# Branch A attention: the value stage of each head pair moved behind the next pair's score stage, with a deeper buffer for the probabilities

A Trainium2 kernel in Tile, reviewed for correctness before it was run.

## The reference

~~~python
import math
import jax, jax.numpy as jnp
from jax import lax
import numpy as np
D_MODEL = 1024
BATCH = 1
SEQ = 512
DEPTH = 1
GRID_W = 64
DILATED_GROUPS = ((128, 1), (512, 4), (2048, 16))
N_GROUPS_A = len(DILATED_GROUPS)
HEADS_PER_GROUP_A = 8
HEAD_DIM_A = 64
N_HEADS_A = N_GROUPS_A * HEADS_PER_GROUP_A
GROUP_WIDTH_A = HEADS_PER_GROUP_A * HEAD_DIM_A
A_QKV_WIDTH = 3 * N_HEADS_A * HEAD_DIM_A
BAND_BLK = 64
N_HEADS_B = 8
N_KV_B = 2
GQA_GROUP_B = N_HEADS_B // N_KV_B
HEAD_DIM_B = 128
B_Q_WIDTH = N_HEADS_B * HEAD_DIM_B
B_KV_WIDTH = N_KV_B * HEAD_DIM_B
ROPE_THETA = 10000.0
Q_BLOCK = 128
N_BRANCHES = 2
GATE_WIDTH = N_BRANCHES * D_MODEL
IN_WIDTH = A_QKV_WIDTH + B_Q_WIDTH + 2 * B_KV_WIDTH + GATE_WIDTH
N_BUCKETS = 32
MAX_DISTANCE = 1024
D_FF = 2816
EPS = 1e-6
NEG_INF = -1e30
kernel_name = 'hybrid_dilated_axial_gqa_macaron'
def rmsnorm(x, g):
    xf = x.astype(jnp.float32)
    y = xf * lax.rsqrt(jnp.mean(xf * xf, axis=-1, keepdims=True) + EPS)
    return (y * g.astype(jnp.float32)).astype(x.dtype)
def swiglu(x, w1, w3, w2):
    return (jax.nn.silu(x @ w1) * (x @ w3)) @ w2
def t5_bucket(rel):
    n = N_BUCKETS // 2
    max_exact = n // 2
    ret = jnp.where(rel > 0, n, 0)
    a = jnp.abs(rel)
    af = jnp.maximum(a, 1).astype(jnp.float32)
    large = max_exact + (jnp.log(af / max_exact) / math.log(MAX_DISTANCE / max_exact)
                         * (n - max_exact)).astype(jnp.int32)
    large = jnp.minimum(large, n - 1)
    return ret + jnp.where(a < max_exact, a, large)
def dilated_group_attention(q, k, v, bias_tab, dilation, half):
    B, S, H, hd = q.shape
    L = S // dilation
    nblk = -(-L // BAND_BLK)
    Lp = nblk * BAND_BLK
    def to_sub(a):
        a = a.reshape(B, L, dilation, H, hd).transpose(0, 2, 1, 3, 4)
        return jnp.pad(a, ((0, 0), (0, 0), (0, Lp - L), (0, 0), (0, 0)))
    def band(a):
        a = jnp.pad(a, ((0, 0), (0, 0), (BAND_BLK, BAND_BLK), (0, 0), (0, 0)))
        blocks = a.reshape(B, dilation, nblk + 2, BAND_BLK, H, hd)
        return jnp.concatenate([blocks[:, :, :-2], blocks[:, :, 1:-1], blocks[:, :, 2:]], axis=3)
    qs = to_sub(q).reshape(B, dilation, nblk, BAND_BLK, H, hd)
    kb = band(to_sub(k))
    vb = band(to_sub(v))
    scores = jnp.einsum('brnqhd,brnkhd->brnhqk', qs, kb,
                        preferred_element_type=jnp.float32) * (hd ** -0.5)
    qi = jnp.arange(BAND_BLK, dtype=jnp.int32)
    ki = jnp.arange(3 * BAND_BLK, dtype=jnp.int32) - BAND_BLK
    rel_steps = ki[None, :] - qi[:, None]
    key_m = jnp.arange(nblk, dtype=jnp.int32)[:, None] * BAND_BLK + ki[None, :]
    valid = ((jnp.abs(rel_steps) <= half)[None]
             & ((key_m >= 0) & (key_m < L))[:, None, :])
    bias = bias_tab[t5_bucket(rel_steps * dilation)].transpose(2, 0, 1)
    scores = scores + bias.astype(jnp.float32)
    scores = jnp.where(valid[None, None, :, None], scores, NEG_INF)
    lse = jax.nn.logsumexp(scores, axis=-1)
    p = jnp.exp(scores - lse[..., None])
    out = jnp.einsum('brnhqk,brnkhd->brnqhd', p.astype(v.dtype), vb)
    out = out.reshape(B, dilation, Lp, H, hd)[:, :, :L]
    out = out.transpose(0, 2, 1, 3, 4).reshape(B, S, H, hd)
    lse = lse.transpose(0, 1, 2, 4, 3).reshape(B, dilation, Lp, H)[:, :, :L]
    lse = lse.transpose(0, 2, 1, 3).reshape(B, S, H)
    return out, lse
def axial_rope_tables(rows):
    row = jnp.repeat(jnp.arange(rows, dtype=jnp.float32), GRID_W)
    col = jnp.tile(jnp.arange(GRID_W, dtype=jnp.float32), rows)
    n_freq = HEAD_DIM_B // 4
    freq = ROPE_THETA ** (-jnp.arange(n_freq, dtype=jnp.float32) / n_freq)
    ang = jnp.concatenate([row[:, None] * freq, col[:, None] * freq], axis=-1)
    return jnp.cos(ang), jnp.sin(ang)
def apply_rope(x, cos, sin):
    xf = x.astype(jnp.float32).reshape(*x.shape[:-1], x.shape[-1] // 2, 2)
    x0, x1 = xf[..., 0], xf[..., 1]
    c = cos[None, :, None, :]
    s = sin[None, :, None, :]
    out = jnp.stack([x0 * c - x1 * s, x0 * s + x1 * c], axis=-1)
    return out.reshape(x.shape).astype(x.dtype)
def gqa_axial_attention(q, k, v, q_norm, k_norm, cos, sin):
    B, S = q.shape[0], q.shape[1]
    q = apply_rope(rmsnorm(q, q_norm), cos, sin)
    k = apply_rope(rmsnorm(k, k_norm), cos, sin)
    scale = HEAD_DIM_B ** -0.5
    qblocks = q.reshape(B, S // Q_BLOCK, Q_BLOCK, N_KV_B, GQA_GROUP_B, HEAD_DIM_B).swapaxes(0, 1)
    def attn_block(qb):
        s = jnp.einsum('bqkgd,bskd->bkgqs', qb, k, preferred_element_type=jnp.float32) * scale
        p = jax.nn.softmax(s, axis=-1)
        return jnp.einsum('bkgqs,bskd->bqkgd', p.astype(v.dtype), v)
    ob = lax.map(attn_block, qblocks)
    return ob.swapaxes(0, 1).reshape(B, S, B_Q_WIDTH)
def hybrid_mixer(h, w_in, b_gate, q_norm, k_norm, rel_bias, w_branch_a, w_branch_b, w_out, cos, sin):
    B, S, D = h.shape
    proj = h @ w_in
    o1 = A_QKV_WIDTH
    o2 = o1 + B_Q_WIDTH
    o3 = o2 + B_KV_WIDTH
    o4 = o3 + B_KV_WIDTH
    pa, pq, pk, pv, pg = proj[..., :o1], proj[..., o1:o2], proj[..., o2:o3], proj[..., o3:o4], proj[..., o4:]
    a = pa.reshape(B, S, 3, N_GROUPS_A, HEADS_PER_GROUP_A, HEAD_DIM_A)
    bias_groups = rel_bias.reshape(N_BUCKETS, N_GROUPS_A, HEADS_PER_GROUP_A)
    outs, lses = [], []
    for g, (window, dil) in enumerate(DILATED_GROUPS):
        o, lse = dilated_group_attention(a[:, :, 0, g], a[:, :, 1, g], a[:, :, 2, g],
                                         bias_groups[:, g], dil, window // (2 * dil))
        outs.append(o)
        lses.append(lse)
    wgt = jax.nn.softmax(jnp.stack(lses, axis=0), axis=0)
    o_a = jnp.sum(wgt[..., None] * jnp.stack(outs, axis=0).astype(jnp.float32), axis=0)
    o_a = o_a.astype(h.dtype).reshape(B, S, GROUP_WIDTH_A)
    o_b = gqa_axial_attention(pq.reshape(B, S, N_HEADS_B, HEAD_DIM_B),
                              pk.reshape(B, S, N_KV_B, HEAD_DIM_B),
                              pv.reshape(B, S, N_KV_B, HEAD_DIM_B),
                              q_norm, k_norm, cos, sin)
    gates = jax.nn.sigmoid((pg + b_gate).reshape(B, S, N_BRANCHES, D))
    merged = gates[:, :, 0] * (o_a @ w_branch_a) + gates[:, :, 1] * (o_b @ w_branch_b)
    return merged @ w_out
def setup_inputs(seed: int = 0) -> dict:
    key = jax.random.key(seed)
    ks = jax.random.split(key, 24)
    f32 = jnp.float32
    def w(k, shape, fan_in):
        return jax.random.normal(k, shape, f32) * (fan_in ** -0.5)
    def gain(k, shape):
        return 1.0 + 0.05 * jax.random.normal(k, shape, f32)
    L, D = DEPTH, D_MODEL
    return {
        'x': jax.random.normal(ks[0], (BATCH, SEQ, D), f32),
        'ffn1_norm': gain(ks[1], (L, D)),
        'ffn1_w1': w(ks[2], (L, D, D_FF), D),
        'ffn1_w3': w(ks[3], (L, D, D_FF), D),
        'ffn1_w2': w(ks[4], (L, D_FF, D), D_FF),
        'mix_norm': gain(ks[5], (L, D)),
        'w_in': w(ks[6], (L, D, IN_WIDTH), D),
        'b_gate': 0.02 * jax.random.normal(ks[7], (L, GATE_WIDTH), f32),
        'q_norm': gain(ks[8], (L, HEAD_DIM_B)),
        'k_norm': gain(ks[9], (L, HEAD_DIM_B)),
        'rel_bias': 0.5 * jax.random.normal(ks[10], (N_BUCKETS, N_HEADS_A), f32),
        'w_branch_a': w(ks[11], (L, GROUP_WIDTH_A, D), GROUP_WIDTH_A),
        'w_branch_b': w(ks[12], (L, B_Q_WIDTH, D), B_Q_WIDTH),
        'w_out': w(ks[13], (L, D, D), D),
        'ffn2_norm': gain(ks[14], (L, D)),
        'ffn2_w1': w(ks[15], (L, D, D_FF), D),
        'ffn2_w3': w(ks[16], (L, D, D_FF), D),
        'ffn2_w2': w(ks[17], (L, D_FF, D), D_FF),
        'final_norm': gain(ks[18], (D,)),
    }
def reference(x, ffn1_norm, ffn1_w1, ffn1_w3, ffn1_w2, mix_norm, w_in, b_gate, q_norm, k_norm,
              rel_bias, w_branch_a, w_branch_b, w_out, ffn2_norm, ffn2_w1, ffn2_w3, ffn2_w2,
              final_norm):
    S = x.shape[1]
    rows = S // GRID_W
    cos, sin = axial_rope_tables(rows)
    for l in range(DEPTH):
        x = x + 0.5 * swiglu(rmsnorm(x, ffn1_norm[l]), ffn1_w1[l], ffn1_w3[l], ffn1_w2[l])
        h = rmsnorm(x, mix_norm[l])
        x = x + hybrid_mixer(h, w_in[l], b_gate[l], q_norm[l], k_norm[l], rel_bias,
                             w_branch_a[l], w_branch_b[l], w_out[l], cos, sin)
        x = x + 0.5 * swiglu(rmsnorm(x, ffn2_norm[l]), ffn2_w1[l], ffn2_w3[l], ffn2_w2[l])
    return rmsnorm(x, final_norm)
_drawn_inputs = setup_inputs
def setup_inputs(seed=0):
    import zlib
    import numpy as np
    out = dict(_drawn_inputs(seed))
    spreads = {}
    factors = {'mix_norm': 7.809, 'b_gate': 8.0, 'q_norm': 8.0, 'k_norm': 8.0, 'ffn2_norm': 2.898}
    for name, (base, spread) in spreads.items():
        noise = np.random.default_rng([zlib.crc32(name.encode()), seed]).standard_normal(out[name].shape)
        drawn = base * np.exp(spread * noise) if base else spread * noise
        out[name] = __import__('jax').numpy.asarray(drawn.astype(out[name].dtype))
    for name, factor in factors.items():
        out[name] = (out[name] * factor).astype(out[name].dtype)
    return out
~~~

## The kernel before

This version passed the check below.

~~~python
import math
from contextlib import ExitStack
import numpy as np
import concourse.bass as bass
import concourse.bacc as bacc
import concourse.tile as tile
from concourse import mybir
from concourse.bass_utils import run_bass_kernel_spmd
F32 = mybir.dt.float32
F32R = mybir.dt.float32r
AF = mybir.ActivationFunctionType
ALU = mybir.AluOpType
PSUM = bass.MemoryType.PSUM
DRAM = bass.MemoryType.DRAM
AHEAD = 2
GAP_X = 23
GAP_V = 4
GAP_S = 2
GAP_B = 1
LAG = 1
T = 512
D = 1024
NK = 8
FF = 2816
NF = 22
EPS = 1e-6
GRID_W = 64
N_BUCKETS = 32
MAX_DISTANCE = 1024
NEG = -1e30
V0, V1, V2 = 383, 255, 255
NV = V0 + V1 + V2
HD_A = 64
HD_B = 128
G_FFN1, G_MIX, G_FFN2, G_FIN, G_BG = 0, 8, 16, 24, 32
GP = 896
NP = GP + 1024
def tile_at(li):
    if li < 4:
        return 256 * li, (256 if li < 3 else 128), (0 if li < 3 else 64)
    return GP + 256 * (li - 4), 256, 256
def f32(t):
    return t.bitcast(F32)
class Layer:
    def __init__(self, ctx, tc, a):
        self.tc, self.nc, self.a = tc, tc.nc, a
        ctx.enter_context(tc.manual_schedule(engines={mybir.EngineType.PE}))
        pool = lambda n, **k: ctx.enter_context(tc.tile_pool(name=n, **k))
        self.dram = pool("dram", bufs=1, space=DRAM)
        self.cst = pool("cst", bufs=1)
        self.wp = pool("wp", bufs=3)
        self.tmp = pool("tmp", bufs=4)
        self.psm = pool("psm", bufs=4, space=PSUM)
        self.psa = pool("psa", bufs=4, space=PSUM)
        nc = self.nc
        c = self.cst
        self.x = [c.tile([128, T], F32, name=f"x{d}") for d in range(NK)]
        self.par = c.tile([128, 48], F32, name="par")
        nc.scalar.dma_start(self.par, a["par"])
        self.ident = c.tile([128, 128], F32, name="ident")
        self.ones = c.tile([128, 1], F32, name="ones")
        nc.vector.memset(self.ones, 1.0)
        self.mhalf = c.tile([128, 4], F32, name="mhalf")
        nc.vector.memset(self.mhalf, -0.5)
        nc.scalar.activation(self.ones, self.ones, AF.Copy)
        self.r = c.tile([128, 8], F32, name="r")
        self.R = c.tile([128, T], F32, name="R")
        self.acc = c.tile([128, T], F32, name="acc")
        self.open_h()
        self.gate_d = self.dram.tile([16, 128, T], F32, name="gate_d")
        self.items = ([("v", g) for g in range(3)] + [("qk", h) for h in range(4)] + [("g", j) for j in range(6)]
                      + [("b", 0), ("g", 6), ("g", 7), ("b", 1), ("b", 2)] + [("g", j) for j in range(8, 16)])
        span = {"v": ("wav", 4), "qk": ("waq", 6), "g": ("wg", 1), "b": ("wb", 4)}
        self.order = [("w13a", i) for i in range(2 * NF)] + [("w2a", i) for i in range(NF)]
        for kind, n in self.items:
            name, m = span[kind]
            self.order += [(name, m * n + i) for i in range(m)]
        self.order += [("wab", i) for i in range(12)] + [("wo", i) for i in range(8)]
        self.order += [("w13b", i) for i in range(2 * NF)] + [("w2b", i) for i in range(NF)]
        self.ready, self.used = [], 0
    def open_h(self):
        self.hctx = ExitStack()
        hp = self.hctx.enter_context(self.tc.tile_pool(name="hp", bufs=1, side="right", reuse_waits="tile"))
        self.hH = [hp.tile([128, T], F32R, name=f"hH{d}") for d in range(NK)]
        self.hL = [hp.tile([128, T], F32R, name=f"hL{d}") for d in range(NK)]
    def split(self, dst_pool, src, shape, tagH, tagL):
        nc = self.nc
        H = dst_pool.tile(shape, F32R, tag=tagH, name=tagH)
        L = dst_pool.tile(shape, F32R, tag=tagL, name=tagL)
        nc.scalar.copy(H, src)
        nc.vector.tensor_sub(L, src, f32(H))
        return H, L
    def prefetch(self):
        name, n = self.order[len(self.ready)]
        raw = self.wp.tile([128, 1024], F32, tag="wr", name="wr")
        self.nc.sync.dma_start(raw, self.a[name][n])
        self.ready.append(self.split(self.wp, raw, [128, 1024], "wh", "wl"))
    def weights(self, name, n):
        assert self.order[self.used] == (name, n), (self.order[self.used], name, n)
        while len(self.ready) < min(len(self.order), self.used + 1 + AHEAD):
            self.prefetch()
        self.used += 1
        return self.ready[self.used - 1]
    def mm3(self, out, lH, lL, rH, rL, start, stop):
        mm = self.nc.tensor.matmul
        mm(out, lH, rH, start=start, stop=False)
        mm(out, lH, rL, start=False, stop=False)
        mm(out, lL, rH, start=False, stop=stop)
    def bank(self):
        return self.psm.tile([128, T], F32, tag="mm", name="mm")
    def aux(self, name):
        return self.psa.tile([128, T], F32, tag="aux", name=name)
    def feat(self, name, n, done):
        ps = self.bank()
        H, L = self.weights(name, n)
        for k in range(NK):
            s = slice(128 * k, 128 * k + 128)
            self.mm3(ps, H[:, s], L[:, s], self.hH[k], self.hL[k], k == 0, k == NK - 1)
            if k == NK - 1:
                done(ps)
            yield
    def pair(self, name, done):
        ws = [self.weights(name, c) for c in range(2)]
        banks = [self.bank() for _ in ws]
        for k in range(NK):
            s = slice(128 * k, 128 * k + 128)
            for c, (H, L) in enumerate(ws):
                self.mm3(banks[c], H[:, s], L[:, s], self.hH[k], self.hL[k], k == 0, k == NK - 1)
                if k == NK - 1:
                    done[c](banks[c])
                yield
    def token(self, name, n, toks, done):
        banks = [self.bank() for _ in toks]
        for c in range(4):
            H, L = self.weights(name, n + c)
            for j, (b, tok) in enumerate(zip(banks, toks)):
                for kk in range(2):
                    k = 2 * c + kk
                    s = slice(512 * kk, 512 * kk + 512)
                    self.mm3(b, tok(self.hH[k]), tok(self.hL[k]), H[:, s], L[:, s], k == 0, k == NK - 1)
                    if k == NK - 1:
                        done(j, b)
                    yield
    def block(self, name, n):
        if n % 8 == 0:
            self.cur = self.weights(name, n // 8)
        s = slice(128 * (n % 8), 128 * (n % 8) + 128)
        return self.cur[0][:, s], self.cur[1][:, s]
    def blocks(self, name, rows):
        n = 0
        for pairs, done in rows:
            ps = self.bank()
            for k, pair in enumerate(pairs):
                self.mm3(ps, *self.block(name, n), *pair, k == 0, k == len(pairs) - 1)
                n += 1
            done(ps)
    @staticmethod
    def weave(main, fill):
        for n in main:
            for _ in range(n):
                next(fill, None)
    def norm_h(self, d, g):
        nc = self.nc
        gc = self.par[:, g + d:g + d + 1]
        nc.scalar.activation(self.hH[d], self.x[d], AF.Copy, scale=gc)
        nc.vector.scalar_tensor_tensor(self.hL[d], self.x[d], gc, f32(self.hH[d]), op0=ALU.mult, op1=ALU.subtract)
    def norm_sq(self, d):
        nc = self.nc
        if d == 0:
            nc.scalar.activation(self.acc, self.x[d], AF.Square)
        else:
            sq = self.tmp.tile([128, T], F32, tag="sq", name="sq", bufs=2)
            nc.scalar.activation(sq, self.x[d], AF.Square)
            eng = nc.vector if d >= NK - 2 else nc.gpsimd
            eng.tensor_add(self.acc, self.acc, sq)
    def rpow(self, dst, src, inv):
        nc = self.nc
        n = dst.shape[-1]
        ms = self.tmp.tile([128, 4], F32, tag="ms", name="ms")[:, :n]
        nc.vector.tensor_scalar(ms, src, inv, EPS, op0=ALU.mult, op1=ALU.add)
        nc.gpsimd.tensor_tensor(dst, ms, self.mhalf[:, :n], op=ALU.pow)
    def stat_r(self, parts=None, tiles=range(4)):
        ps = self.aux("stat")
        todo = [(src, i) for src in parts or [self.acc[:, :]] for i in tiles]
        for n, (src, i) in enumerate(todo):
            c = 128 * (i - tiles[0]) if src.shape[-1] < T else 128 * i
            self.nc.tensor.matmul(ps[:, i:i + 1], src[:, c:c + 128], self.ones, start=n == 0, stop=n == len(todo) - 1)
        s = slice(tiles[0], tiles[-1] + 1)
        self.rpow(self.r[:, s], ps[:, s], 1.0 / D)
    def stat_R(self, tiles=range(4)):
        nc = self.nc
        pr = self.aux("rb")
        for i in tiles:
            nc.tensor.transpose(pr[:, 128 * i:128 * i + 128], self.r[:, i:i + 1].to_broadcast([128, 128]), self.ident)
        s = slice(128 * tiles[0], 128 * tiles[-1] + 128)
        nc.scalar.copy(self.R[:, s], pr[:, s])
    def stat_p(self):
        nc = self.nc
        nc.vector.tensor_copy(self.Rp.rearrange("p (r m) -> p r m", r=4), self.R.rearrange("p (m r) -> p r m", r=4))
        pr = self.aux("rps")
        for r in range(4):
            nc.tensor.transpose(pr[:, r:r + 1], self.Rp[0:1, 128 * r:128 * r + 128], self.ident[0:1, 0:1])
        nc.vector.tensor_copy(self.r[:, 4:8], pr[:, 0:4])
    def ffn(self, s, gnext, hooks, out=None):
        nc, tc = self.nc, self.tc
        with tc.tile_pool(name="g", bufs=1, reuse_waits="tile") as gp:
            g, t = [], {}
            def done1(ps):
                t[1] = self.tmp.tile([128, T], F32, tag="t", name="t1")
                nc.vector.tensor_mul(t[1], ps, self.R)
                nc.scalar.activation(t[1], t[1], AF.Silu)
            def done3(ps):
                t3 = self.tmp.tile([128, T], F32, tag="t", name="t3")
                nc.vector.tensor_mul(t3, ps, self.R)
                self.pin = nc.gpsimd.tensor_mul(t3, t[1], t3)
                g.append(self.split(gp, t3, [128, T], f"gH{len(g)}", f"gL{len(g)}"))
            held = []
            def later(fn):
                return lambda ps: fn(ps) if held is None else held.append((fn, ps))
            def up():
                if s == "a":
                    yield from self.pair("w13a", (later(done1), later(done3)))
                for f in range(s == "a", NF):
                    yield from self.feat("w13" + s, 2 * f, later(done1))
                    yield from self.feat("w13" + s, 2 * f + 1, later(done3))
            def down(d, ps):
                nc.vector.scalar_tensor_tensor(self.x[d], ps, 0.5, self.x[d], op0=ALU.mult, op1=ALU.add)
                if out is None:
                    self.norm_h(d, gnext)
                    self.norm_sq(d)
                    return
                self.norm_sq(d)
                nc.scalar.activation(self.x[d], self.x[d], AF.Copy, scale=self.par[:, gnext + d:gnext + d + 1])
            for n, _ in enumerate(up()):
                if n in hooks:
                    hooks[n]()
                    if hooks[n] == self.stat_R:
                        for fn, ps in held:
                            fn(ps)
                        held = None
            rows = [(g, lambda ps, d=d: down(d, ps)) for d in range(NK)]
            if out is None:
                self.blocks("w2" + s, rows)
                return
            self.blocks("w2" + s, rows[:-1])
            d = NK - 1
            ws = [self.block("w2" + s, d * NF + f) for f in range(NF)]
            halves = []
            def tail(hf):
                cs = slice(256 * hf, 256 * hf + 256)
                tiles = range(2 * hf, 2 * hf + 2)
                self.stat_r([self.acc[:, :], halves[hf]], tiles)
                yield
                self.stat_R(tiles)
                for e in range(NK):
                    y = self.x[e][:, cs]
                    (nc.gpsimd if e in (1, 4) else nc.vector).tensor_mul(y, y, self.R[:, cs])
                    (nc.scalar if hf and e % 2 else nc.sync).dma_start(out[e][:, cs], y)
                yield
            first = None
            for hf in range(2):
                cs = slice(256 * hf, 256 * hf + 256)
                ps = self.bank()
                for f in range(NF):
                    self.mm3(ps[:, 0:256], *ws[f], g[f][0][:, cs], g[f][1][:, cs], f == 0, f == NF - 1)
                    if hf and f in (4, 11):
                        next(first)
                xs = self.x[d][:, cs]
                nc.vector.scalar_tensor_tensor(xs, ps[:, 0:256], 0.5, xs, op0=ALU.mult, op1=ALU.add)
                sq = self.tmp.tile([128, 256], F32, tag="sqh", name="sqh", bufs=2)
                nc.scalar.activation(sq, xs, AF.Square)
                nc.scalar.activation(xs, xs, AF.Copy, scale=self.par[:, gnext + d:gnext + d + 1])
                halves.append(sq)
                first = first or tail(0)
            for _ in tail(1):
                pass
    def bias_load(self, bp):
        nc = self.nc
        self.bt = {}
        for k, shape in (("rel_bias", [32, 24]), ("onehot", [32, NV]), ("vmask", [8, NV])):
            self.bt[k] = bp.tile(shape, F32, name=k)
            nc.sync.dma_start(self.bt[k], self.a[k])
        self.bt["v"] = bp.tile([8, NV], F32, name="v")
        self.zd = self.dram.tile([8, 128, NV], F32, name="zd")
        self.vd = self.dram.tile([8, NV], F32, name="vd")
    def bias_rows(self):
        nc = self.nc
        v, o = self.bt["v"], 0
        for g, n in enumerate((V0, V1, V2)):
            ps = self.aux("bps")
            nc.tensor.matmul(ps[:8, :n], self.bt["rel_bias"][:, 8 * g:8 * g + 8], self.bt["onehot"][:, o:o + n], start=True, stop=True)
            nc.vector.scalar_tensor_tensor(v[:, o:o + n], ps[:8, :n], 8.0, self.bt["vmask"][:, o:o + n], op0=ALU.mult, op1=ALU.add)
            o += n
        nc.gpsimd.dma_start(self.vd, v)
    def bias_spread(self, h):
        src = self.vd[h]
        with self.tc.issue_after(self.pin.ins):
            self.nc.gpsimd.dma_start(self.zd[h], bass.AP(tensor=src.tensor, offset=src.offset, ap=[[0, 128], [1, NV]]))
    def stream(self):
        nc = self.nc
        for kind, n in self.items:
            if kind == "v":
                toks = [(lambda t, r=r: t[:, r:T:4]) if n else (lambda t, r=r: t[:, 128 * r:128 * r + 128]) for r in range(4)]
                def done(j, b, g=n):
                    rc = self.r[:, j + (4 if g else 0):j + (5 if g else 1)]
                    if j % 2:
                        nc.vector.tensor_scalar(self.V[g][:, j, :], b, rc, None, op0=ALU.mult)
                    else:
                        nc.scalar.activation(self.V[g][:, j, :], b, AF.Copy, scale=rc)
                yield from self.token("wav", 4 * n, toks, done)
            elif kind == "qk":
                qk = {}
                for j, (part, g) in enumerate([(0, 0), (1, 0), (0, 1), (1, 1), (0, 2), (1, 2)]):
                    def done(ps, part=part, g=g):
                        t = self.ap.tile([128, T], F32, tag="qk", name="qk", bufs=10)
                        if g == 0:
                            nc.vector.tensor_mul(t, ps, self.R)
                        else:
                            nc.vector.tensor_mul(t.rearrange("p (r m) -> p r m", r=4),
                                                 ps.rearrange("p (m r) -> p r m", r=4),
                                                 self.Rp.rearrange("p (r m) -> p r m", r=4))
                        qk[part, g] = t
                    yield from self.feat("waq", 6 * n + j, done)
                self.qk[n] = qk
            elif kind == "g":
                def done(ps, j=n):
                    z = self.tmp.tile([128, T], F32, tag="t", name="z")
                    nc.vector.tensor_mul(z, ps, self.R)
                    nc.sync.dma_start(self.gate_d[j], z)
                yield from self.feat("wg", n, done)
            else:
                toks = [(lambda t, i=i: t[:, 128 * i:128 * i + 128]) for i in range(4)]
                yield from self.token("wb", 4 * n, toks, lambda i, b, grp=n: self.rope(grp, i, b))
            self.past.add((kind, n))
    def until(self, fill, item):
        while item not in self.past:
            next(fill)
    def scores_a(self, hp, res):
        nc, ap, qk = self.nc, self.ap, self.qk[hp]
        W = []
        for h in range(2):
            w = ap.tile([128, T], F32, tag="W", name="W", bufs=3)
            src = self.zd[2 * hp + h]
            nc.sync.dma_start(w[:, 0:256], bass.AP(tensor=src.tensor, offset=src.offset + 127, ap=[[NV - 1, 128], [1, 256]]))
            nc.sync.dma_start(w[:, 256:512].rearrange("p (a c) -> p a c", a=2),
                              bass.AP(tensor=src.tensor, offset=src.offset + V0 + 127, ap=[[NV - 1, 128], [V1, 2], [1, 128]]))
            W.append(w)
        P = [ap.tile([128, NP], F32, tag="P", name="P", bufs=2) for _ in range(2)]
        MX = ap.tile([128, 8, 2], F32, tag="MX", name="MX", bufs=2)
        SO = ap.tile([128, 2, 8, 4], F32, tag="SO", name="SO", bufs=2)
        for pair in range(4):
            banks = [self.aux("S") for _ in range(2)]
            heads = []
            for h in range(2):
                hs, ps, mv = slice(64 * h, 64 * h + 64), banks[h], []
                for u in range(2):
                    li = 2 * pair + u
                    n, o = tile_at(li)[1], 256 * u
                    if li < 3:
                        mv.append((ps[:, o:o + n], qk[0, 0][hs, 64 + 128 * li:192 + 128 * li],
                                   qk[1, 0][hs, 128 * li:128 * li + 256]))
                    elif li == 3:
                        mv += [(ps[64 * e:64 * e + 64, o:o + 128], qk[0, 0][hs, 448 * e:448 * e + 64],
                                qk[1, 0][hs, 384 * e:384 * e + 128]) for e in range(2)]
                    else:
                        c = slice(128 * (li - 4), 128 * (li - 4) + 128)
                        mv += [(ps[:, o + 128 * (g - 1):o + 128 * g], qk[0, g][hs, c], qk[1, g][hs, c]) for g in (1, 2)]
                heads.append(mv)
            for both in zip(*heads):
                for args in both:
                    nc.tensor.matmul(*args, start=True, stop=True)
            for h in range(2):
                for u in range(2):
                    li = 2 * pair + u
                    off, n, w0 = tile_at(li)
                    nc.vector.tensor_tensor_reduce(P[h][:, off:off + n], banks[h][:, 256 * u:256 * u + n], W[h][:, w0:w0 + n],
                                                   HD_A ** -0.5, -3e38, op0=ALU.add, op1=ALU.max,
                                                   accum_out=MX[:, li, h:h + 1])
            yield GAP_S
        for h in range(2):
            nc.vector.tensor_scalar(SO[:, 0, :, h], MX[:, :, h], -1.0, None, op0=ALU.mult)
            for li in range(8):
                off, n, _ = tile_at(li)
                sl = P[h][:, off:off + n]
                nc.scalar.activation(sl, sl, AF.Exp, bias=SO[:, 0, li, h:h + 1], scale=1.0,
                                     accum_out=SO[:, 0, li, 2 + h:3 + h])
        d0 = self.dram.tile([T, 4], F32, name=f"d0_{hp}")
        d1 = self.dram.tile([T, 4], F32, name=f"d1_{hp}")
        nview = lambda d: d[64:448].rearrange("(i p) s -> p i s", p=128)
        pview = lambda d: d.rearrange("(p r) s -> p r s", r=4)
        q = nc.sync
        q.dma_start(nview(d0), SO[:, 0, 0:3, :])
        for e in range(2):
            q.dma_start(d0[448 * e:448 * e + 64], SO[64 * e:64 * e + 64, 0, 3, :])
        q.dma_start(pview(d1), SO[:, 0, 4:8, :])
        q.dma_start(SO[:, 1, 4:8, :], pview(d0))
        q.dma_start(SO[:, 1, 0:3, :], nview(d1))
        for e in range(2):
            q.dma_start(SO[64 * e:64 * e + 64, 1, 3, :], d1[448 * e:448 * e + 64])
        MN = ap.tile([128, 8, 2], F32, tag="MN", name="MN", bufs=2)
        nc.vector.tensor_tensor(MN, SO[:, 0, :, 0:2], SO[:, 1, :, 0:2], op=ALU.min)
        E = ap.tile([128, 2, 8, 2], F32, tag="E", name="E", bufs=2)
        for s in range(2):
            nc.vector.tensor_sub(E[:, s], MN, SO[:, s, :, 0:2])
        nc.scalar.activation(E, E, AF.Exp)
        L = ap.tile([128, 2, 8, 2], F32, tag="L", name="L", bufs=2)
        nc.vector.tensor_mul(L, E, SO[:, :, :, 2:4])
        nc.vector.tensor_add(MN, L[:, 0], L[:, 1])
        nc.vector.reciprocal(MN, MN)
        F = ap.tile([128, 8, 2], F32, tag="F", name="F", bufs=2)
        nc.vector.tensor_mul(F, E[:, 0], MN)
        res += [P, F]
        yield GAP_X
    def values_a(self, hp, P, F):
        nc, ap, V = self.nc, self.ap, self.V
        po = self.bank()
        pend = []
        def flush():
            for both in zip(*pend.pop(0)):
                for oc, v, p, st, sp in both:
                    nc.tensor.matmul(oc, v, p, start=st, stop=sp)
        def scale(stage):
            for h in range(2):
                for li in (2 * stage, 2 * stage + 1):
                    off, n, _ = tile_at(li)
                    sl = P[h][:, off:off + n]
                    nc.vector.tensor_scalar(sl, sl, F[:, li, h:h + 1], None, op0=ALU.mult)
        scale(0)
        for stage in range(4):
            nb = 3 if stage == 1 else 4
            c0 = 512 * stage if stage < 2 else GP + 512 * (stage - 2)
            heads = []
            for h in range(2):
                ps = self.aux("T")
                pt = ap.tile([128, T], F32, tag="PT", name="PT", bufs=4)
                for b in range(nb):
                    nc.tensor.transpose(ps[:, 128 * b:128 * b + 128], P[h][:, c0 + 128 * b:c0 + 128 * b + 128], self.ident)
                cp = nc.scalar.copy if h else nc.vector.tensor_copy
                cp(pt[:, :128 * nb], ps[:, :128 * nb])
                fs = slice(128 * hp + 64 * h, 128 * hp + 64 * h + 64)
                out = po[64 * h:64 * h + 64]
                vt = lambda g, j: V[g][:, j, fs]
                pc = lambda b, n=128, o=0: pt[:, 128 * b + o:128 * b + o + n]
                qn = lambda i: out[:, 64 + 128 * i:192 + 128 * i]
                if stage == 0:
                    mv = [(qn(0), vt(0, 0), pc(0)), (qn(0), vt(0, 1), pc(1)), (qn(1), vt(0, 1), pc(2)), (qn(1), vt(0, 2), pc(3))]
                elif stage == 1:
                    mv = [(qn(2), vt(0, 2), pc(0)), (qn(2), vt(0, 3), pc(1)), (out[:, 0:64], vt(0, 0), pc(2, 64)),
                          (out[:, 448:512], vt(0, 3), pc(2, 64, 64))]
                else:
                    r0 = 2 * (stage - 2)
                    mv = [(out[:, r0 + u // 2:T:4], vt(1 + u % 2, r0 + u // 2), pc(u)) for u in range(4)]
                heads.append([(*m, stage == 0 and n == 0, stage == 3 and n == 3) for n, m in enumerate(mv)])
            pend.append(heads)
            if len(pend) > 1:
                flush()
            if stage < 3:
                scale(stage + 1)
            yield GAP_V
        flush()
        nc.scalar.copy(self.oH[hp], po)
        nc.vector.tensor_sub(self.oL[hp], po, f32(self.oH[hp]))
    def rope_tables(self, bp):
        nc, a = self.nc, self.a
        cs = bp.tile([128, 4, 2, 64], F32, name="cs")
        nc.sync.dma_start(cs, a["cs"])
        gq = bp.tile([128, 2, 2, 64], F32, name="gq")
        nc.sync.dma_start(gq, a["gqk"])
        self.tabs = []
        for w in range(2):
            GC = bp.tile([128, 4, 2, 64], F32, name=f"GC{w}")
            GS = bp.tile([128, 4, 2, 64], F32, name=f"GS{w}")
            for i in range(4):
                for half in range(2):
                    for dst, e in ((GC, 0), (GS, 1)):
                        nc.vector.scalar_tensor_tensor(dst[:, i, half], gq[:, w, half], 1.0 if w else HD_B ** -0.5, cs[:, i, e],
                                                       op0=ALU.mult, op1=ALU.mult)
            self.tabs.append((GC, GS))
        self.bp = bp
        self.roped = {}
    def rope(self, grp, i, b):
        nc, bp = self.nc, self.bp
        nh = 2 if grp == 0 else 4
        GC, GS = self.tabs[1 if grp == 0 else 0]
        rc = self.r[:, i:i + 1]
        w = 128 * nh
        xk = bp.tile([128, T], F32, tag="xk", name="xk", bufs=4)
        nc.scalar.activation(xk[:, :w], b[:, :w], AF.Copy, scale=rc)
        if grp == 0:
            nc.scalar.activation(self.vH[:, i, :], b[:, 256:512], AF.Copy, scale=rc)
            nc.vector.scalar_tensor_tensor(self.vL[:, i, :], b[:, 256:512], rc, f32(self.vH)[:, i, :], op0=ALU.mult, op1=ALU.subtract)
        sq = self.tmp.tile([128, T], F32, tag="sq", name="sqb", bufs=2)
        nc.scalar.activation(sq[:, :w], xk[:, :w], AF.Square)
        ss = self.tmp.tile([128, 4], F32, tag="ss", name="ss")
        nc.vector.tensor_reduce(ss[:, :nh], sq[:, :w].rearrange("p (h d) -> p h d", d=128), axis=mybir.AxisListType.X, op=ALU.add)
        rs = self.tmp.tile([128, 4], F32, tag="rs", name="rs")
        self.rpow(rs[:, :nh], ss[:, :nh], 1.0 / HD_B)
        x4 = xk[:, :w].rearrange("p (h e d) -> p h e d", h=nh, e=2)
        bc = lambda t: t[:, i].unsqueeze(1).to_broadcast([128, nh, 2, 64])
        xa = bp.tile([128, 4, 2, 64], F32, tag="xa", name="xa", bufs=2)[:, :nh]
        xb = bp.tile([128, 4, 2, 64], F32, tag="xb", name="xb", bufs=2)[:, :nh]
        nc.vector.tensor_mul(x4, x4, rs[:, :nh].unsqueeze(2).unsqueeze(3).to_broadcast([128, nh, 2, 64]))
        nc.vector.tensor_mul(xa, x4, bc(GC))
        nc.gpsimd.tensor_mul(xb, x4, bc(GS))
        nc.vector.tensor_sub(x4[:, :, 0], xa[:, :, 0], xb[:, :, 1])
        nc.vector.tensor_add(x4[:, :, 1], xb[:, :, 0], xa[:, :, 1])
        self.roped[grp, i] = xk
    def rope_t(self, grp, first, gap):
        nc = self.nc
        nh = 2 if grp == 0 else 4
        dH = self.kH if grp == 0 else self.qH[:, 4 * (grp - 1):4 * grp]
        dL = self.kL if grp == 0 else self.qL[:, 4 * (grp - 1):4 * grp]
        for i in range(4):
            yield gap if i else first
            xk = self.roped.pop((grp, i))
            w = 128 * nh
            pt = self.aux("Tq")
            for h in range(nh):
                nc.tensor.transpose(pt[:, 128 * h:128 * h + 128], xk[:, 128 * h:128 * h + 128], self.ident)
            pv = pt[:, :w].rearrange("p (h t) -> p h t", t=128)
            s = slice(128 * i, 128 * i + 128)
            nc.scalar.copy(dH[:, :, s], pv)
            nc.vector.tensor_sub(dL[:, :, s], pv, f32(dH)[:, :, s])
    def attn_b(self, pp):
        nc = self.nc
        qH, qL, kH, kL, vH, vL = self.qH, self.qL, self.kH, self.kL, self.vH, self.vL
        P, po, pend = {}, {}, []
        def score(h, i):
            ps = self.aux("Sb")
            s = slice(128 * i, 128 * i + 128)
            self.mm3(ps, qH[:, h, s], qL[:, h, s], kH[:, h // 4, :], kL[:, h // 4, :], True, True)
            nm = pp.tile([128, 1], F32, tag="nm", name="nm", bufs=4)
            nc.vector.tensor_reduce(nm, ps, axis=mybir.AxisListType.X, op=ALU.max, negate=True)
            p = pp.tile([128, T], F32, tag="P", name="Pb", bufs=8 + LAG)
            lq = pp.tile([128, 1], F32, tag="lq", name="lq", bufs=4)
            nc.scalar.activation(p, ps, AF.Exp, bias=nm, scale=1.0, accum_out=lq)
            nc.vector.reciprocal(lq, lq)
            nc.vector.tensor_scalar(p, p, lq, None, op0=ALU.mult)
            P[h, i] = p
        def flip(h, k):
            pt = self.aux("Tb")
            for j in range(4):
                nc.tensor.transpose(pt[:, 128 * j:128 * j + 128], P[h, j][:, 128 * k:128 * k + 128], self.ident)
            H, L = self.split(pp, pt, [128, T], "PTH", "PTL")
            fs = slice(128 * (h // 4), 128 * (h // 4) + 128)
            pend.append((h, k, vH[:, k, fs], vL[:, k, fs], H, L, k == 0, k == 3))
        def value():
            h, k, *args = pend.pop(0)
            if k == 0:
                po[h] = self.bank()
            self.mm3(po[h], *args)
            if k == 3:
                nc.scalar.copy(qH[:, h, :], po[h])
                nc.vector.tensor_sub(qL[:, h, :], po[h], f32(qH)[:, h, :])
        for s in range(37 + LAG):
            if s < 32:
                score(s // 4, s % 4)
            t = s - 4 - LAG
            if 0 <= t < 32:
                flip(t // 4, t % 4)
            if pend and t > 0:
                value()
            yield GAP_B
        assert not pend
    def mixer(self):
        nc, tc = self.nc, self.tc
        self.past, self.qk = set(), {}
        fill = self.stream()
        with tc.tile_pool(name="oA", bufs=1, reuse_waits="tile") as oa:
            self.oH = [oa.tile([128, T], F32R, name=f"oH{h}") for h in range(4)]
            self.oL = [oa.tile([128, T], F32R, name=f"oL{h}") for h in range(4)]
            with tc.tile_pool(name="A", bufs=1, reuse_waits="tile") as ap:
                self.ap = ap
                self.Rp = ap.tile([128, T], F32, name="Rp")
                self.V = [ap.tile([128, 4, 512], F32, name=f"V{g}") for g in range(3)]
                for n, fn in ((7, self.stat_r), (5, self.stat_R), (5, self.stat_p)):
                    for _ in range(n):
                        next(fill)
                    fn()
                for hp in range(4):
                    self.until(fill, ("qk", hp))
                    res = []
                    self.weave(self.scores_a(hp, res), fill)
                    self.weave(self.values_a(hp, *res), fill)
            self.until(fill, ("g", 5))
            with tc.tile_pool(name="B", bufs=1, reuse_waits="tile") as bp:
                self.qH = bp.tile([128, 8, T], F32R, name="qH")
                self.qL = bp.tile([128, 8, T], F32R, name="qL")
                with tc.tile_pool(name="KV", bufs=1, reuse_waits="tile") as kv:
                    self.kH = kv.tile([128, 2, T], F32R, name="kH")
                    self.kL = kv.tile([128, 2, T], F32R, name="kL")
                    self.vH = kv.tile([128, 4, 256], F32R, name="vH")
                    self.vL = kv.tile([128, 4, 256], F32R, name="vL")
                    with tc.tile_pool(name="Bp", bufs=1, reuse_waits="tile") as b2:
                        self.rope_tables(b2)
                        self.until(fill, ("b", 0))
                        self.weave(self.rope_t(0, 4, 4), fill)
                        self.until(fill, ("b", 1))
                        self.weave(self.rope_t(1, 6, 6), fill)
                        self.until(fill, ("b", 2))
                        self.weave(self.rope_t(2, 6, 6), fill)
                    with tc.tile_pool(name="Ba", bufs=2, reuse_waits="tile") as pp:
                        self.weave(self.attn_b(pp), fill)
                for _ in fill:
                    pass
                self.hctx.close()
                with tc.tile_pool(name="M", bufs=1, reuse_waits="tile") as mp:
                    mH = [mp.tile([128, T], F32R, name=f"mH{d}") for d in range(NK)]
                    mL = [mp.tile([128, T], F32R, name=f"mL{d}") for d in range(NK)]
                    m = {}
                    def gate(j):
                        z = mp.tile([128, T], F32, tag="z", name="zg", bufs=4)
                        nc.sync.dma_start(z, self.gate_d[j])
                        nc.scalar.activation(z, z, AF.Sigmoid, bias=self.par[:, G_BG + j:G_BG + j + 1])
                        return z
                    def done_a(d, ps):
                        m[d] = mp.tile([128, T], F32, tag="ma", name="ma", bufs=2)
                        nc.vector.tensor_mul(m[d], ps, gate(d))
                    def done_b(d, ps):
                        z = gate(NK + d)
                        nc.vector.tensor_mul(z, ps, z)
                        nc.vector.tensor_add(z, z, m[d])
                        nc.scalar.copy(mH[d], z)
                        nc.vector.tensor_sub(mL[d], z, f32(mH[d]))
                    def done_o(d, ps):
                        nc.vector.tensor_add(self.x[d], self.x[d], ps)
                        self.norm_h(d, G_FFN2)
                        self.norm_sq(d)
                    oa_p = list(zip(self.oH, self.oL))
                    ob_p = [(self.qH[:, k, :], self.qL[:, k, :]) for k in range(8)]
                    rows = []
                    for d in range(NK):
                        rows += [(oa_p, lambda ps, d=d: done_a(d, ps)), (ob_p, lambda ps, d=d: done_b(d, ps))]
                    self.blocks("wab", rows)
                    self.open_h()
                    mm = list(zip(mH, mL))
                    self.blocks("wo", [(mm, lambda ps, d=d: done_o(d, ps)) for d in range(NK)])
    def layer(self, out):
        nc, tc = self.nc, self.tc
        raws = [self.wp.tile([128, 1024], F32, tag="wr", name="wr") for _ in range(2)]
        self.ready = [tuple(self.wp.tile([128, 1024], F32R, tag=t, name=t) for t in ("wh", "wl")) for _ in range(2)]
        for d in range(NK):
            nc.sync.dma_start(self.x[d], self.a["x"][d])
            if d % 2 == 0:
                s = slice(128 * d, 128 * d + 256)
                for c in range(2):
                    nc.sync.dma_start(raws[c][:, s], self.a["w13a"][c][:, s])
            self.norm_h(d, G_FFN1)
            if d % 2 == 0:
                for raw, (H, L) in zip(raws, self.ready):
                    nc.scalar.copy(H[:, s], raw[:, s])
                    nc.vector.tensor_sub(L[:, s], raw[:, s], f32(H)[:, s])
        nc.sync.dma_start(self.ident, self.a["ident"])
        def squares():
            for d in range(NK):
                self.norm_sq(d)
        with tc.tile_pool(name="bt", bufs=1, side="right") as bp:
            hooks = {8: squares, 22: self.stat_r, 26: self.stat_R, 40: lambda: self.bias_load(bp), 60: self.bias_rows}
            for h in range(8):
                hooks[80 + 16 * h] = lambda h=h: self.bias_spread(h)
            self.ffn("a", G_MIX, hooks)
        self.mixer()
        self.ffn("b", G_FIN, {7: self.stat_r, 12: self.stat_R}, out)
        self.hctx.close()
def t5_bucket(rel):
    n = N_BUCKETS // 2
    e = n // 2
    ab = np.abs(rel)
    af = np.maximum(ab, 1).astype(np.float32)
    large = e + (np.log(af / e) / math.log(MAX_DISTANCE / e) * (n - e)).astype(np.int32)
    large = np.minimum(large, n - 1)
    return np.where(rel > 0, n, 0) + np.where(ab < e, ab, large)
def constants():
    d0 = np.arange(V0) - 191
    d1 = np.arange(V1) - 127
    d2 = np.arange(V2) - 127
    rel = np.concatenate([d0, 4 * d1, 4 * d2])
    ok = np.concatenate([np.abs(d0) <= 64, np.abs(d1) <= 64, d2 % 4 == 0])
    onehot = (np.arange(N_BUCKETS)[:, None] == t5_bucket(rel)[None, :]).astype(np.float32)
    vmask = np.broadcast_to(np.where(ok, 0.0, 8.0 * NEG).astype(np.float32), (8, NV))
    t = np.arange(T)
    freq = (10000.0 ** (-np.arange(32) / 32)).astype(np.float32)
    ang = np.concatenate([(t // GRID_W).astype(np.float32)[:, None] * freq,
                          (t % GRID_W).astype(np.float32)[:, None] * freq], axis=-1).astype(np.float64)
    cs = np.stack([np.cos(ang), np.sin(ang)], axis=1).astype(np.float32)
    cs = cs.reshape(4, 128, 2, 64).transpose(1, 0, 2, 3)
    return {"onehot": onehot, "vmask": vmask, "cs": cs, "ident": np.eye(128, dtype=np.float32)}
def feat_chunks(w):
    k, n = w.shape
    return w.reshape(k // 128, 128, n // 128, 128).transpose(2, 1, 0, 3).reshape(n // 128, 128, k)
def block_chunks(w):
    k, n = w.shape
    b = w.reshape(k // 128, 128, n // 128, 128).transpose(2, 0, 1, 3).reshape(-1, 8, 128, 128)
    return b.transpose(0, 2, 1, 3).reshape(-1, 128, 1024)
def token_chunks(w):
    k, n = w.shape
    return w.reshape(4, 2, 128, n // 512, 512).transpose(3, 0, 2, 1, 4).reshape(-1, 128, 1024)
def arrange(inp):
    p = {k: np.asarray(v) for k, v in inp.items()}
    out = constants()
    out["x"] = p["x"][0].T.reshape(NK, 128, T)
    col = lambda v: v.reshape(-1, 128).T
    par = np.concatenate([col(p["ffn1_norm"][0]), col(p["mix_norm"][0]), col(p["ffn2_norm"][0]),
                          col(p["final_norm"]), col(p["b_gate"][0])], axis=1)
    out["par"] = par
    out["rel_bias"] = p["rel_bias"]
    half = np.concatenate([np.arange(0, 128, 2), np.arange(1, 128, 2)])
    gqk = np.stack([p["q_norm"][0][half], p["k_norm"][0][half]]).reshape(1, 2, 2, 64)
    out["gqk"] = np.broadcast_to(gqk, (128, 2, 2, 64))
    for s, n in (("a", 1), ("b", 2)):
        w1 = feat_chunks(p[f"ffn{n}_w1"][0])
        w3 = feat_chunks(p[f"ffn{n}_w3"][0])
        out["w13" + s] = np.stack([w1, w3], axis=1).reshape(2 * NF, 128, 1024)
        out["w2" + s] = block_chunks(p[f"ffn{n}_w2"][0])
    w = p["w_in"][0]
    wa = w[:, :4608].reshape(D, 3, 3, 512)
    qk = wa[:, 0:2].reshape(D, 2, 3, 4, 128).transpose(0, 3, 2, 1, 4).reshape(D, 24 * 128)
    out["waq"] = feat_chunks(qk)
    out["wav"] = token_chunks(wa[:, 2].reshape(D, 1536))
    wq = w[:, 4608:5632].reshape(D, 8, 128)[:, :, half].reshape(D, 1024)
    wk = w[:, 5632:5888].reshape(D, 2, 128)[:, :, half].reshape(D, 256)
    out["wb"] = token_chunks(np.concatenate([wk, w[:, 5888:6144], wq], axis=1))
    out["wg"] = feat_chunks(w[:, 6144:])
    out["wab"] = block_chunks(np.concatenate([p["w_branch_a"][0], p["w_branch_b"][0]], axis=0))
    out["wo"] = block_chunks(p["w_out"][0])
    return {k: np.ascontiguousarray(v) for k, v in out.items()}
def emit(tc, aps, out):
    with ExitStack() as ctx:
        Layer(ctx, tc, aps).layer(out)
def kernel(**inputs):
    arrays = arrange(inputs)
    nc = bacc.Bacc("TRN2", target_bir_lowering=False, num_devices=1)
    aps = {k: nc.dram_tensor(f"in_{k}", v.shape, mybir.dt.from_np(v.dtype), kind="ExternalInput").ap()
           for k, v in arrays.items()}
    out = nc.dram_tensor("out_y", (NK, 128, T), F32, kind="ExternalOutput").ap()
    with tile.TileContext(nc) as tc:
        emit(tc, aps, out)
    res = run_bass_kernel_spmd(nc, [{f"in_{k}": v for k, v in arrays.items()}], core_ids=[0])
    y = np.asarray(res.results[0]["out_y"]).reshape(D, T).T
    return np.ascontiguousarray(y)[None]
~~~

## The change

Between the scores and the values of one head pair stands a long chain: exp, statistics through DRAM, and merge weights. The change hides this chain by issuing the scores of pair hp first and then the values of pair hp-1, so TensorE always has independent work. The probability tiles get four slots, so that two pairs can be live together. The idle gap is now spent only once, before the last pair's values, and is filled with steps from the projection stream.

~~~diff
--- before.py
+++ after.py
@@ -12,9 +12,9 @@
 ALU = mybir.AluOpType
 PSUM = bass.MemoryType.PSUM
 DRAM = bass.MemoryType.DRAM
 AHEAD = 2
-GAP_X = 23
+GAP_X = 28
 GAP_V = 4
 GAP_S = 2
 GAP_B = 1
 LAG = 1
@@ -344,9 +344,9 @@
             nc.sync.dma_start(w[:, 0:256], bass.AP(tensor=src.tensor, offset=src.offset + 127, ap=[[NV - 1, 128], [1, 256]]))
             nc.sync.dma_start(w[:, 256:512].rearrange("p (a c) -> p a c", a=2),
                               bass.AP(tensor=src.tensor, offset=src.offset + V0 + 127, ap=[[NV - 1, 128], [V1, 2], [1, 128]]))
             W.append(w)
-        P = [ap.tile([128, NP], F32, tag="P", name="P", bufs=2) for _ in range(2)]
+        P = [ap.tile([128, NP], F32, tag="P", name="P", bufs=4) for _ in range(2)]
         MX = ap.tile([128, 8, 2], F32, tag="MX", name="MX", bufs=2)
         SO = ap.tile([128, 2, 8, 4], F32, tag="SO", name="SO", bufs=2)
         for pair in range(4):
             banks = [self.aux("S") for _ in range(2)]
@@ -409,9 +409,8 @@
         nc.vector.reciprocal(MN, MN)
         F = ap.tile([128, 8, 2], F32, tag="F", name="F", bufs=2)
         nc.vector.tensor_mul(F, E[:, 0], MN)
         res += [P, F]
-        yield GAP_X
     def values_a(self, hp, P, F):
         nc, ap, V = self.nc, self.ap, self.V
         po = self.bank()
         pend = []
@@ -576,13 +575,19 @@
                 for n, fn in ((7, self.stat_r), (5, self.stat_R), (5, self.stat_p)):
                     for _ in range(n):
                         next(fill)
                     fn()
+                held = None
                 for hp in range(4):
                     self.until(fill, ("qk", hp))
                     res = []
                     self.weave(self.scores_a(hp, res), fill)
-                    self.weave(self.values_a(hp, *res), fill)
+                    if held:
+                        self.weave(self.values_a(hp - 1, *held), fill)
+                    held = res
+                for _ in range(GAP_X):
+                    next(fill)
+                self.weave(self.values_a(3, *held), fill)
             self.until(fill, ("g", 5))
             with tc.tile_pool(name="B", bufs=1, reuse_waits="tile") as bp:
                 self.qH = bp.tile([128, 8, T], F32R, name="qH")
                 self.qL = bp.tile([128, 8, T], F32R, name="qL")
~~~

## The check

The check is the build for the chip, then a run in the instruction-level simulator with its race detector on. The run must end, and the outputs must be finite and agree with the reference within bounds. The ways it can end:

A. it passes
B. a data race: two accesses to the same memory (SBUF, PSUM or DRAM) that nothing orders, a PSUM bank conflict among them
C. a semaphore race: a wait that different increments can meet, or an increment or clear that is not ordered with a wait and can change what the wait sees
D. deadlock or hang: instructions wait on each other for ever, whether the build finds the cycle, the simulator stops, or the run times out
E. NaN or inf turns up in an output or on the way
F. wrong values: finite, but they differ from the reference by more than the check allows
G. a read of memory that was never written or still holds another tile's data, or an access out of bounds
H. the build refuses the kernel: no space, an operand or instruction that the hardware rules do not allow, or a check of the builder such as low-precision accumulation
I. the chip stops the program with an error

## The review, before the run

**SBUF space (bytes per partition while pool "A" is open).**
- cst: eight x tiles 16384, R and acc 4096, par, ident and small tiles 800. Total 21280.
- wp: three tags × 3 × 4096 = 36864.
- tmp: sq 4096, t 8192, sqh 2048, ms/ss/rs 384. Total 14720.
- hp, still open on the right side: 16 × 2048 = 32768.
- oA: 8 × 2048 = 16384.
- A without P: Rp 2048, V 24576, qk 10 × 2048 = 20480, W 6144, PT 8192, small tiles 1408. Total 62848.
- P: NP = 1920 floats = 7680 per tile.

With `bufs=2` the sum is 200224. With `bufs=4` it is 215584.

The Trainium skill's SBUF page gives 224 KiB active per partition on trn2, less 16 KiB of DMA-descriptor scratch, so about 208 KiB = 212992. The new total exceeds that by 2592 bytes. Leaving out the tmp tags first used later (sqh, ss, rs) still gives 213280, which is over.

No other phase of the earlier version proves a larger limit. Its widest is the first FFN: 105632 + g 90112 + bt 10848 = 206592. The kernel issues DMAs from gpsimd (`nc.gpsimd.dma_start(self.vd, v)`), so the descriptor scratch is needed.

**PSUM bank slots and TensorE order.** `psm` has four slots. TensorE keeps code order under `manual_schedule(engines={mybir.EngineType.PE})`. Stream steps:
- Three v items take 96 steps and each qk item takes 48. `until(("qk", 3))` therefore returns at step 289, one step into g0. g0 to g5 end at step 336.
- Before: 289 + 8 + 23 + 16 = 336. The stream stopped exactly before ("b", 0).
- After: 289 + 8 (scores 3) + 16 (values 2) = 313; + 28 = 341; + 16 = 357. The last pair now runs 21 steps into ("b", 0).

`token` for ("b", 0) keeps four banks accumulating until c = 3. They are first written at steps 337, 339, 341 and 343. `values_a(3)` first writes `po` in the stage 1 flush, after step 345, when all four slots belong to that token. Their first release needs the `done` at step 362, which is later in TensorE order than the `po` matmul. That is a circular wait, and the build would report it if it got that far.

SBUF space for pool A has to be found before its instructions can be placed, so the space refusal should come first. If the usable limit were above 210.6 KiB, the slot deadlock would be the first failure.

**Checked and safe.**
- `rope` needs `self.tabs`. Its first call is at step 362 and the weave ends at 357, so it is not reached early.
- The weight order assertion follows `self.order`, and the stream's order of weights is unchanged.
- P lifetimes: pairs hp and hp-1 hold four tiles. values(hp-1) is issued before scores(hp+1), so four slots suffice logically.
- F and SO have two slots. F of hp-1 is read in values(hp-1), before the F of hp+1 is written.
- qk: `scores_a` reads its six tiles before the next pair's later tiles need their slots. Values do not read qk.
- `values_a(hp - 1, *held)` uses the right head index for `fs` and `oH`. The final call uses 3.
- The arithmetic is unchanged. V is complete before the first scores, and `po` starts with a single `start=True` per output half.
- The aux tiles of scores and values are not interleaved with each other, so the four psa slots are used as before.

The least trusted line is `name="P", bufs=4`, followed by `GAP_X = 28` with the extra 16 steps of values(2).

Chances: A 3%, B 0.5%, C 0.5%, D 35%, E 0.5%, F 1%, G 1%, H 58%, I 0.5%.

Forecast: H.

## The result

The version was refused by the build.

~~~text
ValueError: Not enough space for pool "A" with 91.375 kb per partition, max_allocated=0 in MemoryType.SB. There was 88.6875 kb per partition left
  Pool allocated at kernel.py:571
  line 742, in kernel: emit(tc, aps, out)
  line 733, in emit: with ExitStack() as ctx:
~~~

## The repair

A later version passed the same check. Against the failing version:

~~~diff
--- before.py
+++ after.py
@@ -13,7 +13,7 @@
 PSUM = bass.MemoryType.PSUM
 DRAM = bass.MemoryType.DRAM
 AHEAD = 2
-GAP_X = 28
+GAP_X = 8
 GAP_V = 4
 GAP_S = 2
 GAP_B = 1
@@ -312,7 +312,7 @@
                 qk = {}
                 for j, (part, g) in enumerate([(0, 0), (1, 0), (0, 1), (1, 1), (0, 2), (1, 2)]):
                     def done(ps, part=part, g=g):
-                        t = self.ap.tile([128, T], F32, tag="qk", name="qk", bufs=10)
+                        t = self.ap.tile([128, T], F32, tag="qk", name="qk", bufs=9)
                         if g == 0:
                             nc.vector.tensor_mul(t, ps, self.R)
                         else:
@@ -339,7 +339,7 @@
         nc, ap, qk = self.nc, self.ap, self.qk[hp]
         W = []
         for h in range(2):
-            w = ap.tile([128, T], F32, tag="W", name="W", bufs=3)
+            w = ap.tile([128, T], F32, tag="W", name="W", bufs=2)
             src = self.zd[2 * hp + h]
             nc.sync.dma_start(w[:, 0:256], bass.AP(tensor=src.tensor, offset=src.offset + 127, ap=[[NV - 1, 128], [1, 256]]))
             nc.sync.dma_start(w[:, 256:512].rearrange("p (a c) -> p a c", a=2),
~~~

## Which parts matter

Each of these was run through the same check:

- only the part of the repair at lines 16 to 16 (from `GAP_X = 28`) of the failing version: was refused by the build, as before
- only the part of the repair at lines 315 to 315 (from `t = self.ap.tile([128, T], F32, tag="qk", name="qk", bufs=10)`) of the failing version: was refused by the build, as before
- only the part of the repair at lines 342 to 342 (from `w = ap.tile([128, T], F32, tag="W", name="W", bufs=3)`) of the failing version: was refused by the build, as before
- the repair without its part at lines 16 to 16 (from `GAP_X = 28`) of the failing version: deadlocked ("DeadlockException: Deadlock detected! / Tile wh_4810 (needed by I-4812, InstTensorCopy from kernel.py::90) is waiting for a slot of tag 'wh' (without tag= or offset=, a tile's tag is its name) of pool 'wp' (bufs=3); all of that tag's slots are held by wh_4640, wh_4677, wh_4730. / Tile mm_4696 (needed by I-4749, InstMatmult from kernel.py::420) is waiting for a slot of tag 'mm' (without tag= or offset=, a tile's tag is its name) of pool 'psm' (bufs=4); all of that tag's slots are held by mm_4671, mm_4672, mm_4673, mm_4674.")
- the repair without its part at lines 315 to 315 (from `t = self.ap.tile([128, T], F32, tag="qk", name="qk", bufs=10)`) of the failing version: was refused by the build, as before
- the repair without its part at lines 342 to 342 (from `w = ap.tile([128, T], F32, tag="W", name="W", bufs=3)`) of the failing version: was refused by the build, as before

## Why

The refusal is about SBUF space for pool "A", opened in `mixer` at kernel.py:571, and one line of the change raises the need: `P = [ap.tile([128, NP], F32, tag="P", name="P", bufs=4) for _ in range(2)]`.

Bytes per partition in pool A:

- `Rp`: 2048.
- `V`: 3 × 8192 = 24576.
- `qk`: 10 × 2048 = 20480.
- `W`: 3 × 2048 = 6144.
- `PT`: 4 × 2048 = 8192.
- `MX`, `SO`, `MN`, `E`, `L`, `F`: 1408.
- `P`: NP = 896 + 1024 = 1920 floats, so 7680 per slot and 30720 for four.

The sum is 93568 bytes, which is exactly the tool's 91.375 kb. What was left was 88.6875 kb, or 90816 bytes, so the pool is 2752 bytes too large. With two `P` slots it needed 78208 bytes (76.375 kb) and fitted.

**What cures it.** `qk` from 10 to 9 slots and `W` from 3 to 2 slots each save 2048 bytes. One alone leaves 91520 bytes (89.375 kb), still too much. Both leave 89472 bytes (87.375 kb), which fits. The runs agree: either part alone, or the repair without either, is refused. This is a real cure: the four `P` slots stay, and the passing run shows that nine `qk` and two `W` slots suffice.

**The GAP_X line.** It has nothing to do with the refusal: it sizes no tile, that part alone is still refused, and the repair without it gets past the refusal. It removes a second fault that the refusal hid, and the run without it deadlocks.

- `until(fill, ("qk", 3))` returns at stream step 289. The last scores add 8 steps, the values of pair 2 add 16, and the gap of 28 ends at step 341. Item ("g", 5) ends at 336, so ("b", 0) is already open.
- In code order the `token` banks come first: all four are written by step 343. The first write to `po` of the last `values_a` follows, in `flush` after step 345. The first `done` of the token comes at step 362, after that flush.
- TensorE keeps code order, so the `po` matmul waits for a slot that cannot be freed until matmuls behind it have run. The message agrees: mm_4696 is needed at kernel.py::420, the matmul in `flush`, and its slots are held by mm_4671 to mm_4674.
- The `wh` copy at kernel.py::90 is the other listed waiter. It is most likely a consequence, since those slots wait for TensorE reads.

With `GAP_X = 8` the gap ends at 321. `po` is first written after step 325, and the weave ends at 337, one step into ("b", 0).

The evidence does not itemise the space used outside pool A. Nor does it show whether other cuts, or other gaps such as 7, would pass (not run).

## On a chip

The build refuses before any program exists, so nothing wrong can run on a chip. The limit is a real one: the Trainium skill's SBUF page gives about 208 KiB usable per partition on trn2 after the DMA-descriptor scratch, and this kernel issues gpsimd DMAs that use that scratch. What an allocation forced past the limit would do is shown by nothing here.

## The review in hindsight

The review was right, and the step that decided it was the sum of every pool open together with pool A. Its figures for A, 62848 without `P` and 7680 per `P` tile, give 93568 bytes with four slots, the tool's 91.375 kb to the byte. It then set the whole against the 208 KiB of the SBUF page rather than the 224 KiB active size, which would have let the pool in.

It also ranked the two faults correctly. It placed the space refusal first and predicted the `po` deadlock over the `psm` slots behind it. The run of the repair without its `GAP_X` part showed that deadlock, with a matmul in `flush` waiting on four consecutively numbered banks.

The overshoot was inexact: 2592 bytes against the tool's 2752. The 160 bytes are not in the sum for pool A; whether they lie in the other pools or in the builder's exact limit is not shown. With a margin below that, the forecast could have gone the wrong way.

## What to carry to other kernels

When a change adds slots to a tag, multiply the new count by the tile's bytes per partition and add it to every pool open at that point, against about 208 KiB on trn2. Here two more slots of 7680 bytes overshot by 2752 bytes, and it took two separate cuts of 2048 to fit.

When work is reordered around a shared filler stream on an in-order engine, recount where the stream stands at each later step. A refusal for space can hide a slot deadlock, so check the schedule as well before cutting buffers.
